# A change to a kernel

A Trainium2 kernel in raw Bass. Each change is traced through the code before it is run; then its result is given, and at the end why.

## The inputs

From the reference program:

~~~python
D_MODEL = 1024
BATCH = 1
SEQ = 512
DEPTH = 1
D_A = D_MODEL
CONV_A_WIDTH = 3
D_R = (D_MODEL * 5) // 4
N_RG_BLOCKS = 10
RG_BLOCK = D_R // N_RG_BLOCKS
CONV_R_WIDTH = 4
RG_C = 8.0
SPLITS = (D_A, 2 * D_A, 3 * D_A, 3 * D_A + D_R, 3 * D_A + 2 * D_R, 3 * D_A + 2 * D_R + D_MODEL)
D_IN = 3 * D_A + 2 * D_R + 2 * D_MODEL
N_EXPERTS = 16
N_GROUPS = 4
EXPERTS_PER_GROUP = N_EXPERTS // N_GROUPS
TOP_K = 2
D_FF_EXPERT = D_MODEL // 2
DN_ALPHA = (2.0 * DEPTH) ** 0.25
DN_BETA = (8.0 * DEPTH) ** -0.25
LN_EPS = 1e-5
kernel_name = 'hybrid_conv_rglru_grouped_moe_deepnorm'
_drawn_inputs = setup_inputs
def setup_inputs(seed: int = 0) -> dict:
    key = jax.random.key(seed)
    ks = jax.random.split(key, 24)
    def nrm(k, shape, scale):
        return jax.random.normal(k, shape, jnp.float32) * scale
    u = jax.random.uniform(ks[10], (DEPTH, D_R), jnp.float32, minval=0.9, maxval=0.999)
    p = u ** (1.0 / RG_C)
    rg_lambda = jnp.log(p) - jnp.log1p(-p)
    return {
        'x': nrm(ks[0], (BATCH, SEQ, D_MODEL), 1.0),
        'w_in': nrm(ks[1], (DEPTH, D_MODEL, D_IN), D_MODEL ** -0.5),
        'conv_a_w': nrm(ks[2], (DEPTH, CONV_A_WIDTH, D_A), CONV_A_WIDTH ** -0.5),
        'w_branch_a': nrm(ks[3], (DEPTH, D_A, D_MODEL), DN_BETA * D_A ** -0.5),
        'conv_r_w': nrm(ks[4], (DEPTH, CONV_R_WIDTH, D_R), CONV_R_WIDTH ** -0.5),
        'conv_r_b': nrm(ks[5], (DEPTH, D_R), 0.01),
        'w_rg_a': nrm(ks[6], (DEPTH, N_RG_BLOCKS, RG_BLOCK, RG_BLOCK), RG_BLOCK ** -0.5),
        'b_rg_a': nrm(ks[7], (DEPTH, N_RG_BLOCKS, RG_BLOCK), 0.01),
        'w_rg_x': nrm(ks[8], (DEPTH, N_RG_BLOCKS, RG_BLOCK, RG_BLOCK), RG_BLOCK ** -0.5),
        'b_rg_x': nrm(ks[9], (DEPTH, N_RG_BLOCKS, RG_BLOCK), 0.01),
        'rg_lambda': rg_lambda,
        'w_branch_r': nrm(ks[11], (DEPTH, D_R, D_MODEL), DN_BETA * D_R ** -0.5),
        'w_out': nrm(ks[12], (DEPTH, D_MODEL, D_MODEL), DN_BETA * D_MODEL ** -0.5),
        'ln1_g': 1.0 + nrm(ks[13], (DEPTH, D_MODEL), 0.02),
        'ln1_b': nrm(ks[14], (DEPTH, D_MODEL), 0.02),
        'w_router': nrm(ks[15], (D_MODEL, N_EXPERTS), D_MODEL ** -0.5),
        'b_router': nrm(ks[16], (N_EXPERTS,), 0.01),
        'w_exp_gate': nrm(ks[17], (DEPTH, N_EXPERTS, D_MODEL, D_FF_EXPERT), D_MODEL ** -0.5),
        'w_exp_up': nrm(ks[18], (DEPTH, N_EXPERTS, D_MODEL, D_FF_EXPERT), D_MODEL ** -0.5),
        'w_exp_down': nrm(ks[19], (DEPTH, N_EXPERTS, D_FF_EXPERT, D_MODEL), DN_BETA * D_FF_EXPERT ** -0.5),
        'ln2_g': 1.0 + nrm(ks[20], (DEPTH, D_MODEL), 0.02),
        'ln2_b': nrm(ks[21], (DEPTH, D_MODEL), 0.02),
    }
def setup_inputs(seed=0):
    import zlib
    import numpy as np
    out = dict(_drawn_inputs(seed))
    spreads = {}
    factors = {'b_rg_a': 84.043, 'b_rg_x': 32.393, 'ln2_g': 25.722, 'ln2_b': 23.947, 'conv_r_b': 2.717}
    for name, (base, spread) in spreads.items():
        noise = np.random.default_rng([zlib.crc32(name.encode()), seed]).standard_normal(out[name].shape)
        drawn = base * np.exp(spread * noise) if base else spread * noise
        out[name] = __import__('jax').numpy.asarray(drawn.astype(out[name].dtype))
    for name, factor in factors.items():
        out[name] = (out[name] * factor).astype(out[name].dtype)
    return out
~~~

## The kernel

This version passes the check below. Parts that the changes do not touch are left out, as marked.

~~~python
from contextlib import ExitStack
import concourse.bass as bass
from concourse import mybir
P = 128
F32 = mybir.dt.float32
F32R = mybir.dt.float32r
BF16 = mybir.dt.bfloat16
I32 = mybir.dt.int32
U32 = mybir.dt.uint32
ACT = mybir.ActivationFunctionType
ALU = mybir.AluOpType
AX = mybir.AxisListType.X
ds = bass.ds
# ... lines 14 to 19 left out
        self.eng, self.sem, self.n = eng, sem, 0
# ... lines 21 to 30 left out
def trunk_moe(nc, x, w_in, conv_a_w, w_branch_a, conv_r_w, conv_r_b, w_rg_a, b_rg_a, w_rg_x, b_rg_x,
              rg_lambda, w_branch_r, w_out, ln1_g, ln1_b, w_router, b_router,
              w_exp_gate, w_exp_up, w_exp_down, ln2_g, ln2_b, out):
    _, S, D = x.shape
    DR = conv_r_b.shape[1]
    NE, DF = w_exp_gate.shape[1], w_exp_gate.shape[3]
    GRP = 4
    NG = NE // GRP
    KD, KR, KF = D // P, DR // P, DF // P
    TT = S // P
    ALPHA = 2.0 ** 0.25
    BLOCKS = NE + (2 * S - 1) // (P + 1)
    ROWS = 2 * S
# ... lines 44 to 59 left out
    out2 = out.rearrange("a s d -> (a s) d")
    win_v = w_in[0].rearrange("(k p) n -> p k n", p=P)
# ... lines 62 to 70 stand in the diff
            return nc.alloc_sbuf_tensor_at(name, shape, dt, offset=base + int(kib * KIB))
        def sem(name):
            return ctx.enter_context(nc.semaphore(name))
# ... lines 74 to 82 left out
        zero = at("zero", 92, [P, D])
# ... lines 84 to 86 left out
        rows = at("rows", 102, [P, P])
# ... lines 88 to 100 left out
        x1 = at("x1", 186, [P, TT, D])
        ident = at("ident", 202, [P, P])
        before = at("before", 202.5, [P, P])
        ones = at("ones", 203, [P, P])
        chan = at("chan", 203.5, [P, P])
        wr = at("wr", 204, [P, KD, NE])
# ... lines 107 to 109 left out
        stat = at("stat", 206, [P, 48])
        dest = at("dest", 205.1875, [P, 2, TT], U32)
# ... lines 112 to 123 stand in the diff
        r4 = [at(f"r4_{i}", 159.5 + 0.0625 * i, [P, TT, NG]) for i in range(8)]
        r1 = [at(f"r1_{i}", 160 + 0.015625 * 2 * i, [P, TT]) for i in range(16)]
# ... lines 126 to 128 left out
        chosen = at("chosen", 155.75, [P, 2, TT, NE])
        rowsum = at("rowsum", 161.75, [P, 2, TT])
# ... lines 131 to 136 stand in the diff
        o_hi = [at(f"o_hi{h}", o, [P, KD, S], F32R) for h, o in enumerate([76, 106])]
        o_lo = [at(f"o_lo{h}", o, [P, KD, S], F32R) for h, o in enumerate([0, 122])]
        st1 = at("st1", 207, [P, TT, 20])
        est = [at(f"est{s}", o, [P, 4, DF]) for s, o in enumerate([16, 24, 32, 40, 106, 114])]
        ehi = [at(f"ehi{s}", o, [P, 4, DF], F32R) for s, o in enumerate([48, 64, 76, 0, 122, 170])]
        elo = [at(f"elo{s}", o, [P, 4, DF], F32R) for s, o in enumerate([56, 96, 84, 8, 130, 178])]
        xe = [at("xe0", 138, [P, D]), at("xe1", 92, [P, D])]
# ... lines 144 to 148 left out
        hb = at("hb", 152, [P, DF])
        hT_hi = at("hT_hi", 154, [P, KF, P], F32R)
        hT_lo = at("hT_lo", 156, [P, KF, P], F32R)
# ... lines 152 to 156 left out
        pairs = [ctx.enter_context(nc.psum_tensor(f"ps{n}", [P, 2, S], F32)) for n in "CDAB"]
        psC = pairs[0:2]
        psA, psB = ([pair[:, i, :] for i in range(2)] for pair in pairs[2:4])
# ... lines 160 to 167 left out
        masks = sem("masks")
# ... lines 169 to 222 left out
        folding = sem("folding")
        fold_t = sem("fold_t")
        x1_done = sem("x1_done")
        x1_t = sem("x1_t")
        x1T_done = sem("x1T_done")
        logit_done = sem("logit_done")
# ... lines 229 to 232 left out
        dest_done = sem("dest_done")
        plan_done = sem("plan_done")
# ... lines 235 to 241 stand in the diff
        pick_t = sem("pick_t")
        pick_done = sem("pick_done")
# ... lines 244 to 246 left out
        dve_step = sem("dve_step")
# ... lines 248 to 253 left out
        d_used = sem("d_used")
        xe_landed = [sem(f"xe_landed{p}") for p in range(2)]
# ... lines 256 to 267 left out
        y_evac = sem("y_evac")
# ... lines 269 to 276 left out
        C_CR = lambda k, j: 3 * KD + k * KR + j
# ... lines 278 to 283 left out
        def load_expert(sp, b, s, expert=None, again=False):
            if again or b > 0:
                if s < 4:
                    sp.wait_ge(gu_lo, b * 4 + (s - 3))
                else:
                    sp.wait_ge(d_lo, b * 2 + (s - 5))
            if expert is not None:
                sp.wait_ge(gu_lo, 4 * NE)
# ... lines 292 to 301 stand in the diff
            def load_x(t):
                sp.dma_start(x1[:, t, :], x2[t * P:(t + 1) * P, :]).then_inc(x_landed[t], 16)
            def load(N, p, src, K=KD):
                if not (isinstance(N, int) and N < 2):
                    sp.wait_ge(w_lo, N - 1)
                    sp.sem_inc(sp_step, 1)
                sp.dma_start(wst[p][:, 0:K, :], src).then_inc(w_landed[p], 16)
# ... lines 309 to 326 left out
            for src, n in ((conv_a_w[0].rearrange("k (j c) -> (k j) c", c=P), 3 * KD),
# ... lines 328 to 333 left out
                sp.dma_start(rows[r:r + n, :], src).then_inc(rows_landed, 16)
# ... lines 335 to 337 left out
            sp.dma_start(wr[:], w_router.rearrange("(k p) e -> p k e", p=P)).then_inc(small_landed, 16)
# ... lines 339 to 372 left out
            for q, v in enumerate((ln1_g, ln1_b)):
                sp.dma_start(ln1_gb[q][:], v.to_broadcast([P, D])).then_inc(ln1_landed, 16)
            load_out(7)
            for s in (2, 3):
                load_expert(sp, 0, s)
            for s in range(2):
                load_expert(sp, 1, s)
# ... lines 380 to 398 stand in the diff
                for s in (4, 5):
                    load_expert(sp, b - 1, s, again=True)
            for s in (4, 5):
                load_expert(sp, NE - 1, s)
# ... lines 403 to 409 left out
            for n, v in enumerate((ln2_g, ln2_b)):
                sp.dma_start(ln2_gb[:, n, :], v.to_broadcast([P, D])).then_inc(ln2_landed, 16)
# ... lines 412 to 414 left out
            for t in range(TT):
                for n in range(2):
                    sp.dma_start(yg[:, n, t, :], ys[n * S + t * P:n * S + (t + 1) * P, :]).then_inc(got[t], 16)
# ... lines 418 to 422 left out
        def _(pool):
            nc.gpsimd.memset(ones[:], 1.0).then_inc(pool_step, 1)
            nc.gpsimd.memset(zero[:], 0.0).then_inc(pool_step, 1)
# ... lines 426 to 430 left out
            nc.gpsimd.affine_select(out=ident[:], in_=ones[:], compare_op=ALU.is_equal, fill=0.0,
                                    base=0, pattern=[[-1, P]], channel_multiplier=1).then_inc(masks, 1)
            nc.gpsimd.affine_select(out=before[:], in_=ones[:], compare_op=ALU.is_gt, fill=0.0,
                                    base=0, pattern=[[1, P]], channel_multiplier=-1).then_inc(masks, 1)
            pool.wait_ge(masks, 2)
# ... lines 436 to 460 stand in the diff
                                        in_=yb[b % 2][:], in_offset=None, bounds_check=ROWS - 1,
                                        oob_is_err=False).then_inc(y_stored[b % 2] if b < NE - 1 else more_stored, 16)
# ... lines 463 to 469 stand in the diff
                    pool.indirect_dma_start(
                        out=tab, out_offset=bass.IndirectOffsetOnAxis(ap=dest[:, n, t:t + 1], axis=0),
                        in_=pick[:, n, t, :], in_offset=None).then_inc(scat, 16)
# ... lines 473 to 486 stand in the diff
                with pool.Fori(0, more) as i:
                    pool.wait_ge(more_stored, i * 16 + 16)
                    pool.wait_ge(xe_t, i + NE)
                    pool.dma_start(cur[:], tab[ds(i * P + NE * P, P), :]).then_inc(cur_landed, 16)
                    pool.wait_ge(cur_landed, i * 16 + 16)
                    pool.sem_inc(pool_step, 1)
                    pool.indirect_dma_start(out=xe[0][:], out_offset=None, in_=x1d,
                                            in_offset=bass.IndirectOffsetOnAxis(ap=cur[:, 0:1].bitcast(U32), axis=0)
# ... lines 495 to 501 stand in the diff
        def _(pe):
            def x_back(t):
# ... lines 504 to 506 left out
                for k in range(KD):
                    mm = pe.transpose(psC[t % 2][:, k // 4, (k % 4) * P:(k % 4 + 1) * P],
                                      x1[:, t, k * P:(k + 1) * P], ident[:])
                mm.then_inc(xt_t, 1)
# ... lines 511 to 521 left out
            pe.wait_ge(masks, 1)
# ... lines 523 to 533 left out
            pe.transpose(psB[0][:, 0:NROW], rows[0:NROW, :], ident[0:NROW, 0:NROW]).then_inc(chan_t, 1)
# ... lines 535 to 550 left out
            def rg(j, p, first=False):
# ... lines 552 to 559 left out
                mm.then_inc(rg_done, 1)
# ... lines 561 to 583 left out
            for N0, bank, moving, read, K in (
# ... lines 585 to 587 left out
                    (N_GR, psB, (xT_hi, xT_lo), gr_read, KD),
                    (N_BR, psA, (hg_hi, hg_lo), mf_done, KR)):
                if N0 == N_GA:
                    pe.wait_ge(ya_done, KD)
# ... lines 592 to 602 stand in the diff
                n = KR if N0 == N_YR else KD
# ... lines 604 to 607 left out
                with pe.Fori(1, n // 2) as i:
# ... lines 609 to 615 stand in the diff
                for k in range(KD):
                    if t == 0:
                        if h == 0:
# ... lines 619 to 626 stand in the diff
                                   stop=(k == KD - 1))
                mm.then_inc(o_done, 1)
            def r_back(t, h):
                pe.wait_ge(r_done, h * TT + t + 1)
                for k in range(4 * h, 4 * h + 4):
                    mm = pe.transpose(out_ps[t][:, h, (k % 4) * P:(k % 4 + 1) * P],
                                      x1[:, t, k * P:(k + 1) * P], ident[:])
                return mm
            def rows_back(t):
                r_back(t, 0)
                r_back(t, 1).then_inc(x1_t, 1)
# ... lines 638 to 640 left out
            def router_part(t, ks):
                for k in ks:
                    mm = pe.matmul(logit_ps[t], x1T[:, t, k, :], wr[:, k, :],
                                   start=(k == 0), stop=(k == KD - 1))
                return mm
# ... lines 646 to 675 stand in the diff
                              start=(q == 0), stop=False)
                pe.matmul(psB[1][:, t * NE:(t + 1) * NE], before_b[:], sel[:, t, :], start=(t == 0), stop=True)
            for q in range(TT):
                mm = pe.matmul(psB[1][:, TT * NE:(TT + 1) * NE], ones_b[:], sel[:, q, :],
                               start=(q == 0), stop=(q == TT - 1))
            mm.then_inc(pos_done, 1)
            def rows_t(b, p, landed, count):
                pe.wait_ge(landed, count)
                if not (isinstance(b, int) and b == 0):
# ... lines 685 to 691 stand in the diff
                if not first:
                    pe.wait_ge(xe_l, b + 1)
                for s in parts:
# ... lines 695 to 699 left out
                    for k in range(4):
# ... lines 701 to 703 left out
                        mm = pe.matmul(psA[s // 2], x_lo[:, q, :], ehi[s][:, k, :], start=False,
                                       stop=(q == KD - 1))
                    mm.then_inc(gu_used, 1)
            def hidden_t(b, first=False):
                pe.wait_ge(h_done, b + 1)
# ... lines 709 to 727 stand in the diff
                    mm = pe.matmul(pick_ps[e][:, 0:2], chosen_by[:, e - 1, q, :], tokid[:, q, :],
                                   start=(q == 0), stop=(q == TT - 1))
                mm.then_inc(pick_t, 1)
# ... lines 731 to 733 left out
            for k in range(KD):
                if k == 4:
                    pe.wait_ge(x1_done, TT)
                for t in range(TT):
                    if k == 0:
                        pe.wait_ge(first_done, t + 1)
                    mm = pe.matmul(psC[0][:, k // 4, (k % 4) * P:(k % 4 + 1) * P], x1[:, t, k * P:(k + 1) * P],
                                   first_by[:, t, :], start=(t == 0), stop=(t == TT - 1))
                if k == 3:
                    mm.then_inc(x0_t, 1)
                    pe.wait_ge(by_done, 1)
                    picks(1)
            mm.then_inc(xe_t, 1)
# ... lines 747 to 779 left out
            for t in range(TT):
                if t == TT - 1:
                    pe.wait_ge(y_evac, (more + NE) * 2)
# ... lines 783 to 793 left out
        def _(act):
# ... lines 795 to 929 left out
            def e_round(b, s, first=False):
                act.wait_ge(e_landed[s], b * 16 + 16)
                if not first:
                    if s < 4:
                        act.wait_ge(gu_used, b * 4 + (s - 3))
                    else:
                        act.wait_ge(d_used, b * 2 + (s - 5))
                A(ehi[s][:], est[s][:], ACT.Copy).then_inc(gu_hi if s < 4 else d_hi, 1)
            act.wait_ge(mg_l, KD)
            def rT_copy(t, halves=(0, 1)):
                lo, n = 4 * halves[0], 4 * len(halves)
                A(x1T[:, t, lo:lo + n], out_ps[t][:, halves[0]:halves[-1] + 1, :].rearrange("p a (k c) -> p (a k) c", c=P),
                  ACT.Copy).then_inc(x1T_done, 1)
# ... lines 943 to 954 left out
            act.wait_ge(x1_t, 1)
# ... lines 956 to 958 left out
            act.wait_ge(x1_t, 2)
# ... lines 960 to 962 left out
            act.wait_ge(x1_t, 3)
            rT_copy(2)
            act.wait_ge(x1_t, 4)
            rT_copy(3, (0,))
            act.wait_ge(x1_t, 5)
            rT_copy(3, (1,))
            std(3)
            A(decay[:, 7, 0:1], ones[:, 0:1], ACT.Exp)
            act.wait_ge(lmax_done, 1)
# ... lines 972 to 977 stand in the diff
                    act.wait_ge(gu_used, b * 4)
                A(xe_hi[:], psC[0][:].rearrange("p a (k c) -> p (a k) c", c=P), ACT.Copy).then_inc(xe_h, 1)
            def rows_half(q):
                A(xe_hi[:, 4 * q:4 * q + 4], psC[0][:, q, :].rearrange("p (k c) -> p k c", c=P), ACT.Copy
                  ).then_inc((x0_h, xe_h)[q], 1)
# ... lines 983 to 987 left out
            def hidden_round(b, first=False):
                act.wait_ge(h_t, b + 1)
                if not first:
# ... lines 991 to 1003 stand in the diff
            rows_half(1)
            def turn(b):
                e_round(b + 1, 0)
                e_round(b + 1, 1)
                silu(b)
# ... lines 1009 to 1024 stand in the diff
            e_round(2, 0)
            e_round(2, 1)
            silu(1)
            act.wait_ge(xe_t, 3)
# ... lines 1029 to 1046 stand in the diff
            more = act.value_load(plan[0:1, 7:8], min_val=0, max_val=BLOCKS - NE)
            act.wait_ge(y_stored[0], NE // 2 * 16)
            with act.If(more > 0):
                with act.Fori(0, more) as i:
# ... lines 1051 to 1055 left out
                    for s in range(2):
                        e_round(b, 4 + s)
                    hidden_round(b)
# ... lines 1059 to 1065 stand in the diff
        def _(dve):
            V = nc.vector
# ... lines 1068 to 1080 left out
            V.tensor_copy(chan[:, 0:NROW], psB[0][:, 0:NROW]).then_inc(chan_ready, 1)
# ... lines 1082 to 1181 left out
            dve.wait_ge(small_landed, 32)
            dve.wait_ge(masks, 3)
# ... lines 1184 to 1190 stand in the diff
                    chain.link(V.tensor_tensor_scan(_tile(zbuf, j), _tile(zbuf, j), _tile(ibuf, j), 0.0,
                                                    ALU.mult, ALU.add))
# ... lines 1193 to 1195 left out
                    V.scalar_tensor_tensor(tmp[1][:], tmp[5][:], 1.0 / GELU_A, yr[p][:],
                                           ALU.add, ALU.mult).then_inc(y_q, 1)
# ... lines 1198 to 1220 left out
            dve.wait_ge(fold_t, 1)
# ... lines 1222 to 1241 left out
            def e_rest(b, s):
                if s < 4:
                    dve.wait_ge(gu_hi, b * 4 + (s + 1))
                else:
                    dve.wait_ge(d_hi, b * 2 + (s - 3))
                V.tensor_tensor(elo[s][:], est[s][:], ehi[s][:], ALU.subtract).then_inc(gu_lo if s < 4 else d_lo, 1)
# ... lines 1248 to 1281 left out
            def variance(u, n, count, eps=LN_EPS):
# ... lines 1283 to 1290 left out
                ins.then_inc(var_done, 1)
            def rstd(u, n, count):
                dve.wait_ge(std_done, count)
                chain.link(V.reciprocal(stat[:, 32 + u:32 + u + n], stat[:, 30 + u:30 + u + n]))
                for v in range(u, u + n):
                    ins = V.scalar_tensor_tensor(stat[:, 34 + v:35 + v], stat[:, 32 + v:33 + v],
# ... lines 1297 to 1300 left out
            def scale_rows(row, src, u, gb, done):
                chain.link(V.scalar_tensor_tensor(row, src, stat[:, 24 + 2 * u:25 + 2 * u], gb[:, 0, :],
                                                  ALU.subtract, ALU.mult))
                V.scalar_tensor_tensor(row, row, stat[:, 38 + u:39 + u], gb[:, 1, :],
                                       ALU.mult, ALU.add).then_inc(done, 1)
# ... lines 1306 to 1316 left out
            for t in range(TT):
                residual(1, t)
# ... lines 1319 to 1324 stand in the diff
                chain.link(V.tensor_tensor(o, a, b, op))
            def red(o, a, op):
                chain.link(V.tensor_reduce(o, a, AX, op))
            ex, iota3 = r16[1], iota_e[:].unsqueeze(1).to_broadcast([P, TT, NE])
            lb, inside = r16[2], r16[4]
            def beats(o, v):
                o = o[:].rearrange("p g (a b) -> p g a b", b=4)
                for d, mine, other in ((1, o[:, :, 0:3, 0], o[:, :, 0:3, 3]),
# ... lines 1333 to 1335 left out
                    ins = V.tensor_tensor(other, v[:, :, d:4], v[:, :, 0:4 - d], ALU.is_gt)
# ... lines 1337 to 1339 left out
            for t in range(TT):
                dve.wait_ge(logit_done, max(t + 1, TT - 1))
                ins = V.scalar_tensor_tensor(lb[:, t, :], logit_ps[t], st1[:, t, 18:19],
# ... lines 1343 to 1345 left out
            V.tensor_tensor(r16[0][:], lb[:], b16(r1[0][:]), ALU.subtract).then_inc(lmax_done, 1)
# ... lines 1347 to 1358 left out
            for e in range(3):
                ins = V.tensor_scalar(keys[:, e, :], sel[:, :, e], -1000.0, 1000.0, ALU.mult, ALU.add)
# ... lines 1361 to 1364 left out
            pos, row = r16[13], r16[14]
            at_pos = psB[1][:, 0:TT * NE].rearrange("p (t e) -> p t e", e=NE)
            def listed(e):
                dve.wait_ge(key_done, e + 1)
                for t in range(TT):
                    ins = V.tensor_scalar(chosen_by[:, e - 1, t, :], slots[:], keys[:, e, t:t + 1], None, ALU.is_equal)
                ins.then_inc(by_done, 1)
            def picked(e):
                dve.wait_ge(pick_t, e)
                V.tensor_scalar(pick0[:, e:e + 1], pick_ps[e][:, 0:1], pick_ps[e][:, 1:2],
                                None, ALU.add).then_inc(pick_done, 1)
            for e in range(3):
                V.tensor_tensor(keys[:, e, :], keys[:, e, :], at_pos[:, :, e], ALU.add).then_inc(key_done, 1)
            dve.wait_ge(key_done, 1)
            for t in range(TT):
                V.tensor_scalar(first_by[:, t, :], slots[:], keys[:, 0, t:t + 1], None, ALU.is_equal
# ... lines 1381 to 1387 stand in the diff
            for n in range(2, TT):
                chain.link(V.scalar_tensor_tensor(ext, cnt, float(n * P), ext, ALU.is_gt, ALU.add))
            chain.link(V.tensor_tensor_scan(inc, ones[:, 0:NE], ext, 0.0, ALU.mult, ALU.add))
            tt(bb, inc, ext, ALU.subtract)
# ... lines 1392 to 1397 stand in the diff
            chain.link(V.scalar_tensor_tensor(row[:], row[:], 1.0, sel[:], ALU.add, ALU.mult))
            V.tensor_reduce(rowsum[:, 0, :], row[:], AX, ALU.max)
# ... lines 1400 to 1413 stand in the diff
            tt(paid[0][:], r16[8][:], r16[3][:], ALU.mult)
            tt(paid[1][:], r16[8][:], paid[0][:], ALU.subtract)
            for n in range(2):
# ... lines 1417 to 1429 stand in the diff
                                ALU.subtract).then_inc(xe_l, 1)
            def hidden(b, first=False):
# ... lines 1432 to 1435 left out
                V.tensor_tensor(hb[:], sg[:], psA[1], ALU.mult).then_inc(h_done, 1)
# ... lines 1437 to 1539 left out
~~~

## The check

Each version is built for the chip and then run in the instruction-level simulator with its race detector on. The run must end, and the outputs must be finite and agree with the reference within bounds. A version can fail by a data race, a semaphore race, a deadlock, NaN or inf, wrong values, a read of memory that it has not written, or a refusal by the build. The simulator fills memory that was never written with NaN and refuses most reads of bytes that still belong to an earlier tile. The race detector takes semaphore waits and drains, with what follows from them, as order. Queue order serves between TensorE's matmuls and transposes, except in the row-tile case below; on another engine it does not order a compute instruction's write after an earlier compute instruction's read, whatever the distance. It also counts as data races, when nothing orders them, two engines on one PSUM bank and 32-partition quadrant, reads included; two matmuls from different row tiles of one tiling mode into one bank and quadrant; and two Pool instructions in which different Q7 cores both read or both write the same 16 partitions, the cores being counted from each operand's start partition. A wait on an engine's compute instruction covers its earlier compute instructions. Most reads of SBUF or PSUM bytes last written under another tensor's name are refused, padding included.

## Change 1, to the kernel above

~~~diff
--- before.py
+++ after.py
@@ -62,9 +62,9 @@
     wba_v = w_branch_a[0].rearrange("(k p) n -> p k n", p=P)
     wbr_v = w_branch_r[0].rearrange("(k p) n -> p k n", p=P)
     wout_v = w_out[0].rearrange("(k p) n -> p k n", p=P)
-    x1d = nc.dram_tensor("x1d", (ROWS + P, D), F32, kind="Internal").ap()
+    x1d = nc.dram_tensor("x1d", (S + P, D), F32, kind="Internal").ap()
     ys = nc.dram_tensor("ys", (ROWS + P, D), F32, kind="Internal").ap()
-    tab = nc.dram_tensor("tab", (BLOCKS * P, 2), I32, kind="Internal").ap()
+    tab = nc.dram_tensor("tab", (BLOCKS * P, 3), I32, kind="Internal").ap()
     with ExitStack() as ctx:
         base = (nc.sbuf_base + 31) // 32 * 32
         def at(name, kib, shape, dt=F32):
@@ -112,12 +112,12 @@
         ones_b = at("ones_b", 205.5, [P, P], BF16)
         before_b = at("before_b", 205.75, [P, P], BF16)
         slots = at("slots", 206.25, [P, P], BF16)
-        pick = at("pick", 206.5, [P, 2, TT, 2], I32)
-        lists = at("lists", 206.625, [P, BLOCKS, 2], I32)
-        vacant = at("vacant", 102.5, [P, P, 2], I32)
+        pick = at("pick", 206.5, [P, 2, TT, 3], I32)
+        lists = at("lists", 206.625, [P, BLOCKS, 3], I32)
+        vacant = at("vacant", 102.5, [P, P, 3], I32)
         plan = at("plan", 205.25, [P, 8], I32)
         pick0 = at("pick0", 204.84375, [P, 4], U32)
-        cur = at("cur", 205.28125, [P, 2], I32)
+        cur = at("cur", 205.28125, [P, 3], I32)
         keys = at("keys", 205.3125, [P, 3, TT])
         tokid = at("tokid", 205.375, [P, TT, 2], BF16)
         r16 = [at(f"r16_{i}", 154 + 0.25 * i, [P, TT, NE]) for i in range(20)]
@@ -131,6 +131,7 @@
         x1T = at("x1T", 170, [P, TT, KD, P])
         ln1_gb = [at("ln1_g", 92, [P, D]), at("ln1_b", 72, [P, D])]
         wr_b = at("wr_b", 202.5, [P, KD, NE])
+        wr_sum = at("wr_sum", 207.6875, [P, 2, NE])
         folded = at("folded", 207.3125, [P, 2, NE])
         shift = at("shift", 207.4375, [P, TT, NE])
         o_st = [at(f"o_st{p}", 174 + 4 * p, [P, 2, S]) for p in range(3)]
@@ -235,7 +236,6 @@
         trash_zeroed = sem("trash_zeroed")
         tab_cleared = sem("tab_cleared")
         x1_stored = sem("x1_stored")
-        x1_again = sem("x1_again")
         key_done = sem("key_done")
         first_done = sem("first_done")
         by_done = sem("by_done")
@@ -292,10 +292,13 @@
             e = b if expert is None else expert
             w = (w_exp_gate, w_exp_up, w_exp_down)[s // 2]
             w = w[0, e] if isinstance(e, int) else w[0, ds(e, 1)].rearrange("a k n -> (a k) n")
+            rows = w.rearrange("(p k) n -> p k n", p=P)
             if s < 4:
-                src = w.rearrange("(k p) n -> p k n", p=P)[:, 4 * (s % 2):4 * (s % 2) + 4, :]
+                if isinstance(b, int) and b == 0 and expert is None:
+                    rows = w.rearrange("(k p) n -> p k n", p=P)
+                src = rows[:, 4 * (s % 2):4 * (s % 2) + 4, :]
             else:
-                src = w.rearrange("(k p) n -> p k n", p=P)[:, :, (s - 4) * DF:(s - 3) * DF]
+                src = rows[:, 2 * (s - 4):2 * (s - 4) + 2, :].rearrange("p k (a n) -> p (k a) n", n=DF)
             sp.dma_start(est[s][:], src).then_inc(e_landed[s], 16)
         @block.sync
         def _(sp):
@@ -380,19 +383,17 @@
             for t in range(TT - 1):
                 sp.wait_ge(x1_done, t + 1)
                 sp.dma_start(x1d[t * P:(t + 1) * P, :], x1[:, t, :]).then_inc(x1_stored, 16)
+            load_expert(sp, 1, 2)
             sp.wait_ge(o_done, HALVES * TT)
             for s in (4, 5):
                 load_expert(sp, 0, s)
+            load_expert(sp, 1, 3)
             sp.wait_ge(x1_done, TT)
             sp.dma_start(x1d[S - P:S, :], x1[:, TT - 1, :]).then_inc(x1_stored, 16)
-            for s in range(2, 4):
-                load_expert(sp, 1, s)
-            for t in range(TT):
-                sp.dma_start(x1d[S + t * P:S + (t + 1) * P, :], x1[:, t, :]).then_inc(x1_again, 16)
+            for s in range(4):
+                load_expert(sp, 2, s)
             for s in range(4, 6):
                 load_expert(sp, 1, s)
-            for s in range(4):
-                load_expert(sp, 2, s)
             with sp.Fori(3, NE) as b:
                 for s in range(4):
                     load_expert(sp, b, s, again=True)
@@ -436,25 +437,27 @@
             nc.gpsimd.tensor_copy(before_b[:], before[:]).then_inc(masks, 1)
             nc.gpsimd.tensor_copy(ones_b[:], ones[:]).then_inc(masks, 1)
             for n in range(2):
-                nc.gpsimd.iota(pick[:, n, :, 0], pattern=[[P, TT]], base=n * S,
-                               channel_multiplier=1).then_inc(masks, 1)
+                for q in range(2):
+                    nc.gpsimd.iota(pick[:, n, :, q], pattern=[[P, TT]], base=n * q * S,
+                                   channel_multiplier=1).then_inc(masks, 1)
             nc.gpsimd.iota(tokid[:, :, 0], pattern=[[0, TT]], base=0, channel_multiplier=1,
                            allow_small_or_imprecise_dtypes=True).then_inc(masks, 1)
             nc.gpsimd.iota(tokid[:, :, 1], pattern=[[P, TT]], base=0, channel_multiplier=0,
                            allow_small_or_imprecise_dtypes=True).then_inc(masks, 1)
-            nc.gpsimd.iota(vacant[:, :, 0], pattern=[[1, P]], base=ROWS,
-                           channel_multiplier=0).then_inc(masks, 1)
-            nc.gpsimd.memset(vacant[:, :, 1], 0).then_inc(masks, 1)
-            pool.wait_ge(masks, 10)
+            for q, row in enumerate((S, ROWS)):
+                nc.gpsimd.iota(vacant[:, :, q], pattern=[[1, P]], base=row,
+                               channel_multiplier=0).then_inc(masks, 1)
+            nc.gpsimd.memset(vacant[:, :, 2], 0).then_inc(masks, 1)
+            pool.wait_ge(masks, 13)
             pool.wait_ge(tile_done, 20)
             pool.dma_start(tab.rearrange("(b p) w -> b p w", p=P), vacant[0:BLOCKS]).then_inc(tab_cleared, 16)
-            pool.dma_start(x1d[ROWS:ROWS + P, :], zero[:]).then_inc(trash_zeroed, 16)
+            pool.dma_start(x1d[S:S + P, :], zero[:]).then_inc(trash_zeroed, 16)
             pool.wait_ge(tab_cleared, 16)
             pool.wait_ge(trash_zeroed, 16)
-            def gather(b, idx, n=ROWS):
-                pool.indirect_dma_start(out=xe[b % 2][:], out_offset=None, in_=x1d[0:n, :],
+            def gather(b, idx):
+                pool.indirect_dma_start(out=xe[b % 2][:], out_offset=None, in_=x1d,
                                         in_offset=bass.IndirectOffsetOnAxis(ap=idx, axis=0),
-                                        bounds_check=n - 1, oob_is_err=False).then_inc(xe_landed[b % 2], 16)
+                                        bounds_check=S - 1, oob_is_err=False).then_inc(xe_landed[b % 2], 16)
             def scatter(b, idx):
                 pool.wait_ge(y_evac, b * 2 + 2)
                 pool.indirect_dma_start(out=ys, out_offset=bass.IndirectOffsetOnAxis(ap=idx, axis=0),
@@ -463,7 +466,7 @@
             pool.wait_ge(x1_stored, 16 * TT)
             for e in (1, 2):
                 pool.wait_ge(pick_done, e)
-                gather(e, pick0[:, e:e + 1], S)
+                gather(e, pick0[:, e:e + 1])
             pool.wait_ge(dest_done, 1)
             for n in range(2):
                 for t in range(TT):
@@ -473,14 +476,13 @@
             pool.wait_ge(scat, 16 * 2 * TT)
             pool.dma_start(lists[:], tab.rearrange("(b p) w -> p b w", p=P)).then_inc(lists_landed, 16)
             pool.wait_ge(lists_landed, 16)
-            pool.wait_ge(x1_again, 16 * TT)
             for b in range(3, NE):
                 pool.wait_ge(xe_t, b - 1)
                 gather(b, lists[:, b, 0:1].bitcast(U32))
                 if b >= 4:
-                    scatter(b - 4, lists[:, b - 4, 0:1].bitcast(U32))
+                    scatter(b - 4, lists[:, b - 4, 1:2].bitcast(U32))
             for b in range(NE - 4, NE):
-                scatter(b, lists[:, b, 0:1].bitcast(U32))
+                scatter(b, lists[:, b, 1:2].bitcast(U32))
             pool.wait_ge(plan_done, 2)
             more = pool.value_load(plan[0:1, 7:8], min_val=0, max_val=BLOCKS - NE)
             with pool.If(more > 0):
@@ -495,7 +497,7 @@
                                             ).then_inc(more_landed, 16)
                     pool.wait_ge(y_evac, i * 2 + (2 * NE + 2))
                     pool.sem_inc(pool_step, 1)
-                    pool.indirect_dma_start(out=ys, out_offset=bass.IndirectOffsetOnAxis(ap=cur[:, 0:1].bitcast(U32),
+                    pool.indirect_dma_start(out=ys, out_offset=bass.IndirectOffsetOnAxis(ap=cur[:, 1:2].bitcast(U32),
                                                                                          axis=0),
                                             in_=yb[0][:], in_offset=None).then_inc(more_stored, 16)
         @block.tensor
@@ -592,11 +594,8 @@
                 if N0 == N_GR:
                     pe.wait_ge(hg_done, KR)
                     pe.wait_ge(folding, 1)
-                    for n in range(2):
-                        for k in range(KD):
-                            mm = pe.matmul(psC[0][:, 0, n * NE:(n + 1) * NE], ones[:], (wr, wr_b)[n][:, k, :],
-                                           start=(k == 0), stop=(k == KD - 1))
-                    mm.then_inc(fold_t, 1)
+                    pe.matmul(psC[0][:, 0, 0:2 * NE], ones[:], wr_sum[:].rearrange("p a e -> p (a e)"),
+                              start=True, stop=True).then_inc(fold_t, 1)
                 if N0 == N_BR:
                     pe.wait_ge(ga_read, KD)
                     pe.wait_ge(hg_l, KR)
@@ -609,7 +608,7 @@
                     for p in range(2):
                         pe.wait_ge(read, 2 * i + (p - 1))
                         tile(2 * i + (N0 + p), p, bank[p], moving, K)
-            def out_tile(h, t, between=None):
+            def out_tile(h, t, between={}):
                 if t == TT - 1:
                     pe.wait_ge(mf_done, KD)
                 cols = slice(t * P, (t + 1) * P)
@@ -619,8 +618,8 @@
                             pe.wait_ge(mg_l, k + 1)
                         if k % 2 == 0:
                             pe.wait_ge(o_l, h * KD // 2 + k // 2 + 1)
-                    if between is not None and k == KD // 2:
-                        between()
+                    for step in between.get(k, ()):
+                        step()
                     pe.matmul(out_ps[t][:, h, :], mg_hi[:, k, cols], o_hi[h][:, k, :], start=(k == 0), stop=False)
                     pe.matmul(out_ps[t][:, h, :], mg_lo[:, k, cols], o_hi[h][:, k, :], start=False, stop=False)
                     mm = pe.matmul(out_ps[t][:, h, :], mg_hi[:, k, cols], o_lo[h][:, k, :], start=False,
@@ -646,30 +645,30 @@
             def router(t):
                 pe.wait_ge(x1T_done, t + 1)
                 router_part(t, range(KD)).then_inc(logit_done, 1)
-            def between_2():
-                rows_back(1)
-                router(0)
-            def between_3():
-                rows_back(2)
-                r_back(3, 0).then_inc(x1_t, 1)
+            def back_first(t):
+                r_back(t, 0).then_inc(x1_t, 1)
+            def router_start(t):
+                pe.wait_ge(x1T_done, t + 1)
+                router_part(t, range(0, 4))
+            def router_end(t):
+                router_part(t, range(4, KD)).then_inc(logit_done, 1)
             pe.wait_ge(gr_read, KD)
             for t in range(TT):
                 out_tile(0, t)
             out_tile(1, 0)
-            out_tile(1, 1, lambda: rows_back(0))
-            out_tile(1, 2, between_2)
-            out_tile(1, 3, between_3)
-            router(1)
-            router(2)
+            out_tile(1, 1, {4: [lambda: rows_back(0)]})
+            out_tile(1, 2, {4: [lambda: rows_back(1)], 6: [lambda: router(0)]})
+            out_tile(1, 3, {3: [lambda: rows_back(2), lambda: back_first(3)], 5: [lambda: router(1)],
+                            7: [lambda: router_start(2)]})
+            router_end(2)
             r_back(3, 1).then_inc(x1_t, 1)
-            pe.wait_ge(x1T_done, TT)
-            router_part(3, range(0, 4))
+            router_start(3)
             pe.wait_ge(x1T_done, TT + 1)
-            router_part(3, range(4, KD)).then_inc(logit_done, 1)
+            router_end(3)
             pe.wait_ge(gu_hi, 1)
             warm(14, psC[1][:, 1, :])
             pe.wait_ge(sel_done, 1)
-            pe.wait_ge(masks, 8)
+            pe.wait_ge(masks, 10)
             for t in range(TT):
                 for q in range(t):
                     pe.matmul(psB[1][:, t * NE:(t + 1) * NE], ones_b[:], sel[:, q, :],
@@ -685,7 +684,7 @@
                     pe.wait_ge(xe_l, b)
                 for k in range(KD):
                     mm = pe.transpose(psC[0][:, k // 4, (k % 4) * P:(k % 4 + 1) * P],
-                                      xe[p][:, k * P:(k + 1) * P], ident[:])
+                                      xe[p][:].rearrange("p (c k) -> p k c", k=KD)[:, k, :], ident[:])
                 mm.then_inc(xe_t, 1)
             def gate_up(b, first=False, parts=range(4), rows=None):
                 x_hi, x_lo = rows or (xe_hi, xe_lo)
@@ -709,19 +708,23 @@
                 if not first:
                     pe.wait_ge(h_l, b)
                 for k in range(KF):
-                    mm = pe.transpose(psC[1][:, 0, k * P:(k + 1) * P], hb[:, k * P:(k + 1) * P], ident[:])
+                    mm = pe.transpose(psC[1][:, 0, k * P:(k + 1) * P],
+                                  hb[:].rearrange("p (c k) -> p k c", k=KF)[:, k, :], ident[:])
                 mm.then_inc(h_t, 1)
             def down(b, first=False):
                 pe.wait_ge(h_l, b + 1)
+                if not first:
+                    pe.wait_ge(y_evac, b * 2)
                 for s in range(2):
-                    if not first:
-                        pe.wait_ge(y_evac, b * 2 + (s - 1))
                     pe.wait_ge(d_lo, b * 2 + (s + 1))
-                    for k in range(KF):
-                        pe.matmul(psB[s], hT_hi[:, k, :], ehi[4 + s][:, k, :], start=(k == 0), stop=False)
-                        pe.matmul(psB[s], hT_hi[:, k, :], elo[4 + s][:, k, :], start=False, stop=False)
-                        mm = pe.matmul(psB[s], hT_lo[:, k, :], ehi[4 + s][:, k, :], start=False,
-                                       stop=(k == KF - 1))
+                    for q in range(2):
+                        k = 2 * s + q
+                        for n in range(2):
+                            at_k = 2 * q + n
+                            pe.matmul(psB[n], hT_hi[:, k, :], ehi[4 + s][:, at_k, :], start=(k == 0), stop=False)
+                            pe.matmul(psB[n], hT_hi[:, k, :], elo[4 + s][:, at_k, :], start=False, stop=False)
+                            mm = pe.matmul(psB[n], hT_lo[:, k, :], ehi[4 + s][:, at_k, :], start=False,
+                                           stop=(k == KF - 1))
                     mm.then_inc(d_used, 1)
             def picks(e):
                 for q in range(TT):
@@ -972,6 +975,7 @@
             A(r16[1][:], r16[0][:], ACT.Exp).then_inc(exp_done, 1)
             act.wait_ge(o_done, HALVES * TT)
             e_round(0, 4, first=True)
+            e_round(0, 5, first=True)
             def rows_round(b, first=False):
                 act.wait_ge(xe_t, b + 1)
                 if not first:
@@ -991,13 +995,13 @@
                     act.wait_ge(d_used, b * 2)
                 A(hT_hi[:], psC[1][:, 0, :].rearrange("p (k c) -> p k c", c=P), ACT.Copy).then_inc(h_h, 1)
             def y_out(b, s):
-                act.wait_ge(d_used, b * 2 + (s + 1))
+                act.wait_ge(d_used, b * 2 + 2)
                 if b < 2:
                     act.wait_ge(lists_landed, 16)
                 else:
                     act.wait_ge(y_stored[b % 2], b // 2 * 16)
                 A(yb[b % 2][:, s * DF:(s + 1) * DF], psB[s], ACT.Copy,
-                  scale=lists[:, b, 1:2].bitcast(F32)).then_inc(y_evac, 1)
+                  scale=lists[:, b, 2:3].bitcast(F32)).then_inc(y_evac, 1)
             act.wait_ge(x0_t, 1)
             rows_half(0)
             act.wait_ge(xe_t, 1)
@@ -1009,16 +1013,16 @@
                 rows_round(b + 1)
                 e_round(b + 1, 2)
                 e_round(b + 1, 3)
+                e_round(b, 4)
+                e_round(b, 5)
+                hidden_round(b)
                 for s in range(2):
-                    e_round(b, 4 + s)
                     y_out(b - 1, s)
-                hidden_round(b)
             e_round(1, 0)
             e_round(1, 1)
             act.wait_ge(xe_t, 2)
             A(xe1_hi[:], psC[0][:].rearrange("p a (k c) -> p (a k) c", c=P), ACT.Copy).then_inc(xe_h, 1)
             silu(0, first=True)
-            e_round(0, 5, first=True)
             e_round(1, 2)
             e_round(1, 3)
             hidden_round(0, first=True)
@@ -1029,18 +1033,19 @@
             A(xe_hi[:], psC[0][:].rearrange("p a (k c) -> p (a k) c", c=P), ACT.Copy).then_inc(xe_h, 1)
             e_round(2, 2)
             e_round(2, 3)
+            e_round(1, 4)
+            e_round(1, 5)
+            hidden_round(1)
             for s in range(2):
-                e_round(1, 4 + s)
                 y_out(0, s)
-            hidden_round(1)
             for b in range(2, NE - 1):
                 turn(b)
             silu(NE - 1)
             e_round(NE - 1, 4)
-            y_out(NE - 2, 0)
+            e_round(NE - 1, 5)
             hidden_round(NE - 1)
-            e_round(NE - 1, 5)
-            y_out(NE - 2, 1)
+            for s in range(2):
+                y_out(NE - 2, s)
             for s in range(2):
                 y_out(NE - 1, s)
             act.wait_ge(plan_done, 2)
@@ -1059,7 +1064,7 @@
                     act.wait_ge(d_used, b * 2 + 2)
                     act.wait_ge(more_stored, i * 16 + 16)
                     A(yb[0][:], pairs[3][:].rearrange("p a s -> p (a s)"), ACT.Copy,
-                      scale=lists[:, ds(b, 1), 1].bitcast(F32)).then_inc(y_evac, 2)
+                      scale=lists[:, ds(b, 1), 2].bitcast(F32)).then_inc(y_evac, 2)
             for t in range(TT):
                 _std(act, TT + t, var_done, std_done, stat, t % 2, 1)
         @block.vector
@@ -1184,7 +1189,9 @@
             for v, c0 in ((wr_b, C_BN), (wr, C_G)):
                 chain.link(V.tensor_tensor(v[:], wr[:],
                                            chan[:, c0:c0 + KD].unsqueeze(2).to_broadcast([P, KD, NE]), ALU.mult))
-            dve.sem_inc(folding, 1)
+            for n, v in enumerate((wr, wr_b)):
+                ins = V.tensor_reduce(wr_sum[:, n, :], v[:].rearrange("p k e -> p e k"), AX, ALU.add)
+            ins.then_inc(folding, 1)
             def gelu_r(i):
                 for p in range(2):
                     j = 2 * i + p
@@ -1319,6 +1326,8 @@
                 norm(t)
                 if t < TT - 1:
                     spread(t)
+                if t in (1, 2):
+                    e_rest(0, t + 1)
             def b16(v):
                 return v.unsqueeze(2).to_broadcast([P, TT, NE])
             def tt(o, a, b, op):
@@ -1381,7 +1390,6 @@
                                 ).then_inc(first_done, 1)
             spread_half(TT - 1, 1, x1_done)
             listed(1)
-            listed(2)
             V.tensor_copy(pos[:], at_pos)
             chain.link(V.tensor_copy(cnt, psB[1][:, TT * NE:(TT + 1) * NE]))
             chain.link(V.tensor_scalar(ext, cnt, float(P), None, ALU.is_gt))
@@ -1392,6 +1400,7 @@
             tt(bb, bb, iota_e[:], ALU.subtract)
             V.tensor_scalar(row[:], pos[:], float(P), None, ALU.is_ge)
             chain.link(V.tensor_scalar(bb, bb, float(P), float((NE - 1) * P), ALU.mult, ALU.add))
+            picked(1)
             tt(row[:], row[:], bb.unsqueeze(1).to_broadcast([P, TT, NE]), ALU.mult)
             tt(row[:], row[:], pos[:], ALU.add)
             chain.link(V.scalar_tensor_tensor(row[:], iota3, float(P), row[:], ALU.mult, ALU.add))
@@ -1400,14 +1409,11 @@
             red(r1[1][:], row[:], ALU.add)
             chain.link(V.tensor_tensor(rowsum[:, 1, :], r1[1][:], rowsum[:, 0, :], ALU.subtract))
             chain.link(V.tensor_scalar(dest[:], rowsum[:], -1.0, None, ALU.add))
-            picked(1)
             def rows_half(q):
                 dve.wait_ge((x0_h, xe_h)[q], 1)
                 V.tensor_tensor(xe_lo[:, 4 * q:4 * q + 4], psC[0][:, q, :].rearrange("p (k c) -> p k c", c=P),
                                 xe_hi[:, 4 * q:4 * q + 4], ALU.subtract).then_inc((x0_l, xe_l)[q], 1)
             rows_half(0)
-            rows_half(1)
-            picked(2)
             paid = [r16[6], r16[7]]
             tt(r16[8][:], ex[:], sel[:], ALU.mult)
             tt(r16[3][:], row[:], b16(rowsum[:, 0, :]), ALU.is_equal)
@@ -1417,13 +1423,14 @@
                 V.tensor_reduce(r1[5 + n][:], paid[n][:], AX, ALU.add)
             red(r1[7][:], r16[8][:], ALU.add)
             chain.link(V.reciprocal(r1[8][:], r1[7][:]))
-            dve.wait_ge(masks, 6)
+            dve.wait_ge(masks, 8)
             for n in range(2):
-                ins = V.scalar_tensor_tensor(pick[:, n, :, 1].bitcast(F32), r1[5 + n][:], 1.0 / ALPHA, r1[8][:],
+                ins = V.scalar_tensor_tensor(pick[:, n, :, 2].bitcast(F32), r1[5 + n][:], 1.0 / ALPHA, r1[8][:],
                                              ALU.mult, ALU.mult)
             ins.then_inc(dest_done, 1)
-            e_rest(0, 2)
-            e_rest(0, 3)
+            rows_half(1)
+            listed(2)
+            picked(2)
             def rows_rest(b):
                 dve.wait_ge(xe_h, b + 1)
                 V.tensor_tensor(xe_lo[:], psC[0][:].rearrange("p a (k c) -> p (a k) c", c=P), xe_hi[:],
~~~

### Trace

1. The diff, hunk by hunk.
- `x1d` shrinks to `S + P` rows; `tab`, `pick`, `lists`, `vacant`, `cur` grow to three words a row; `wr_sum` is new at 207.6875.
- `x1_again` and its four stores go.
- `load_expert` reads weights as `(p k)`, except gate/up of block 0. Down loads are split by contraction rows.
- SP order: (1,2), (0,4), (0,5), (1,3), last x1 store, (2,0..3), (1,4), (1,5).
- Pool: extra iotas, `masks` total 10 to 13. Column 0 drives gathers, 1 drives scatters, 2 is the gate.
- PE: one folding matmul; `between` becomes a dict; `masks` wait 10; strided transposes; `down` fills both psB banks in each half.
- ACT: `e_round(0, 5)` is earlier; both down rounds and `hidden_round` precede `y_out`.
- DVE: two reduces feed `folding`; `e_rest(0, 2)` and `(0, 3)` move into the norm loop; `picked(1)` is earlier, `listed(2)` and `picked(2)` later.

2. Sizes. BLOCKS = 16 + 1023 // 129 = 23. `pick` is 96 B against a 128 B gap before `lists`. `lists` is 276 B from 206.625, ending near 206.895, below `st1` at 207. `cur` is 12 B in the 32 B before `keys`. `shift` is 256 B and ends at 207.6875, where `wr_sum` (128 B) starts and runs to 207.8125 KiB = 212800 B. The limit of about 208 KiB is 212992 B, leaving 192 B for `base`, whose value is not printed. `vacant` is now 1536 B, 102.5 to 104; the owner of 103.5 to 104 during the early phase is in left-out lines, apart from `elo[1]` (96 to 104), which already overlapped it. Both points remain residual.

3. Do the `masks` counts match? `affine_select` gives 1, 2; `before_b` 3, `ones_b` 4; four `pick` iotas 5 to 8; `tokid` 9, 10; `vacant` iotas 11, 12; memset 13. DVE writes `pick` column 2 after `masks, 8`; PE reads `tokid` after 10; Pool sends `vacant` after 13. The `wr_b` overlay of `before` still waits for 3, the cast that reads it. All match.

4. Table contents. `base=n * q * S` gives column 0 = token and column 1 = n*512 + token. Vacant rows hold 512+j and 1024+j. Gathers use `bounds_check=S - 1`, so vacant lanes are skipped. Could a skipped lane of `xe` be NaN? Blocks 1 and 2 use `pick0`, where an empty slot sums to 0 and fetches row 0, so both `xe` buffers are fully written before block 3. The overflow loop reads rows up to 639, inside the 640 rows of `x1d`, with the tail zeroed and waited for by `trash_zeroed`. Its scatter reaches 1151, inside `ys`. All token rows are in `x1d` after `x1_stored, 16 * TT`, so dropping `x1_again` loses nothing.

5. Contraction layout. With `(p k)`, partition c of chunk k holds weight row c*8+k. The transpose of `"p (c k) -> p k c"` puts x column c*8+k there. Block 0 comes from `first_by` with contiguous columns k*128+c, and its exception keeps `(k p)`. An overflow block passes `expert`, so it takes the new form with gathered rows. Down: row c*4+k, `hb` column c*4+k, k = 2s+q. `est` slot 2q+n holds local row q, column half n, exactly `at_k`. The operands are legal: steps run along the free dimension in SBUF.

6. `down` in PSUM. `psB[0]` and `psB[1]` are two 2 KiB banks, so the two open groups do not clear each other's bits; the Trainium skill's PSUM page limits the clear to one bank. Start comes at k=0 and stop at k=3, and `y_out` waits `d_used >= 2b+2` for both banks. Before rewriting, `down(b)` waits `y_evac >= 2b`.

7. Does that close a cycle with ACT? In turn b, ACT needs `d_used` 2b-1 and 2b, i.e. `down(b-1)`. That needs `y_evac` 2b-2, made by `y_out(b-2)` in turn b-1. Then `hidden_round(b)` releases `h_l`, and `y_out(b-1)` follows without needing `down(b)`. First: `down(0)` has no evacuation wait. Last: `e_round(15, 5)` needs `d_used >= 30`, from `down(14)`, which needs `y_evac` 28, done in turn 14. In overflow, b=16+i needs `y_evac` 32+2i, matching the increments of 2. No cycle.

8. SP. (1,2) waits `gu_lo >= 3`, (1,3) waits 4, and (2,0..3) wait 5 to 8. ACT's (1,2) and (1,3) rounds need only `gate_up(0)`, and all rounds of block 2's four tiles precede `e_round(1, 4)`, so loading (1,4) last is safe. `est[2]` is overwritten only after DVE's rest, itself after ACT's high part. The steady loop uses the same order.

9. Earlier `e_rest(0, 2)`: does it write live bytes? `elo[2]` 84 to 92 lies in `o_hi[0]`; `elo[3]` 8 to 16 lies in `o_lo[0]`. On PE both are read only by `out_tile(0, ·)`, finished before `out_tile(1, 1)`, whose result `residual(1, 1)` consumes. `mg_hi` and `mg_lo` coexist with those operands, so cannot share the bytes. Could the wait on `gu_hi >= 3` stall? ACT's round (0,2) is in left-out lines. If it follows `x1_t` 1 or 2, PE reaches both without `residual(1, 2)`. If it sat behind `std(2)` it would lock. This cannot be settled here.

10. Earlier `e_round(0, 5)` writes `ehi[5]`, 170 to 178, over `x1T`. Is PE still reading? ACT has passed `lmax_done`, which follows `logit_done` 4, which follows the last router matmul. Ordered.

11. PE interleaving. `rows_back(2)` at k=3 of tile 3 needs `residual(1, 2)`, whose tile is complete. `router(1)` needs `x1T_done` 2, `router_start(2)` needs 3, and neither needs tile (1,3). `back_first(3)` writes bank half 0 while half 1 accumulates. `x1_t` still runs 1 to 5 and `logit_done` 1 to 4. `logit_ps` is unprinted; its bank is not settled.

12. Folding. `chain.link` orders the products before the reduces; the increment sits on the second reduce, which covers the first. `wr_sum` is completely written as [P,2,16]; `(wr, wr_b)` keeps the old column order, and the ones matmul sums partitions. Same totals, fp32.

13. Picks. `picked(1)` follows `listed(1)`, and PE does `picks(1)` after `by_done` 1. `rows_half(1)` needs `xe_t` 1, incremented before `picks(2)`'s place as far as printed, and needs no `by_done` 2. Then `listed(2)` frees `picks(2)`. Pool's order `pick_done` 2 then `dest_done` is met, since DVE waits for no Pool result between. `chosen_by`'s placement is unprinted.

14. Weighing. No printed line yields a fault. The riskiest new access is the early `ehi[5]` write over `x1T`, closed by `act.wait_ge(lmax_done, 1)`. Residual risk is the hidden ACT order in step 9, then the unseen owners of 103.5 to 104 and of the space after 207.6875. The forecast is a pass.

Verdict before the run: it passes the check (chance of passing: 77 in 100).

### Result

The version passed the check.

## Why change 1 passed

A near version failed with a data race:

~~~text
RaceCondition: Single-core race (core 0)
READ(x1_86) without proper synchronization with prior op WRITE(x1_86) which is DVE instruction #415, but this READ is only synchronized with DVE instructions through #414.
[cut]
~~~

From that version to this one (the hunks that bear on the fault; 15 others are left out):

~~~diff
--- before.py
+++ after.py
@@ -294,4 +295,6 @@
             rows = w.rearrange("(p k) n -> p k n", p=P)
             if s < 4:
+                if isinstance(b, int) and b == 0 and expert is None:
+                    rows = w.rearrange("(k p) n -> p k n", p=P)
                 src = rows[:, 4 * (s % 2):4 * (s % 2) + 4, :]
             else:
@@ -741,6 +741,5 @@
                     if k == 0:
                         pe.wait_ge(first_done, t + 1)
-                    mm = pe.matmul(psC[0][:, k // 4, (k % 4) * P:(k % 4 + 1) * P],
-                                   x1[:, t, :].rearrange("p (c k) -> p k c", k=KD)[:, k, :],
+                    mm = pe.matmul(psC[0][:, k // 4, (k % 4) * P:(k % 4 + 1) * P], x1[:, t, k * P:(k + 1) * P],
                                    first_by[:, t, :], start=(t == 0), stop=(t == TT - 1))
                 if k == 3:
~~~

The tightest place is the build of block 0's transposed rows. PE starts it after `first_done`, but waits `x1_done, TT` only at `if k == 4`. Steps k = 0 to 3 read `x1[:, t, k * P:(k + 1) * P]`, columns 0 to 511. DVE's `spread_half(TT - 1, 1, x1_done)`, queued after the four `first_by` writes, finishes the second half of the last token tile, columns 512 to 1023. The body of `spread_half` is left out, but the split of the waits fits that reading.

The new `(p k)` weight layout would pair with a strided row read. The near version did that with `"p (c k) -> p k c"`: at k = 0 the columns are 0, 8, ..., 1016, half of them in the unfinished part. Its message fits: a READ of `x1_86` against DVE write #415, ordered only through #414. Likely #414 is the last `first_by` write and #415 the write in `spread_half`; the message names neither.

This version reads contiguous columns, and `load_expert` keeps `"(k p) n -> p k n"` for block 0's gate and up weights, so the contraction rows still match. The code and the message decide it: a semaphore wait orders only the writes it covers, so the columns read before `x1_done, TT` must be already finished.

On a chip. No chip run of this version is shown, and a pass in the simulator leaves that open.

The trace in hindsight. The forecast was right. Steps 5 and 7 carried it: step 5 paired block 0's contiguous columns with its `(k p)` weights, step 7 ruled out a cycle through `y_evac`. Step 5 checked values and the legality of the operands only; no step tested the half-row read against `x1_done`, and step 14 named `ehi[5]` as the riskiest access instead. Step 13's "DVE waits for no Pool result between" leaves out that `dve.wait_ge(masks, 8)` stands between `picked(1)` and `dest_done`; those increments come early, so nothing blocks. Steps 2, 9, 11 and 13 left unprinted lines open (space and the 103.5 owner, ACT's (0,2) round, `logit_ps`, `chosen_by`); step 12 relied on `chain.link`, whose body is left out. The pass settles these in the build and the simulator only.

To carry over. When a change permutes the contraction layout between weights and activations, check which columns each early step now reads against producers that finish a row in halves. A strided view can touch the unfinished half before the wait that guards it.
